# A change to a kernel

A Trainium2 kernel in raw Bass for eight cores. Each change is traced through the code before it is run; then its result is given, and at the end why.

## The inputs

From the reference program:

~~~python
D_MODEL = 2048
BATCH = 2
SEQ = 8192
DEPTH = 1
MIX_WIDTH = D_MODEL
HEAD_DIM = 128
POOL_WINDOWS = (2, 4, 8, 16)
N_POOL_GROUPS = len(POOL_WINDOWS)
POOL_WIDTH = MIX_WIDTH // 4
POOL_GROUP_DIM = POOL_WIDTH // N_POOL_GROUPS
ATTN_WIDTH = MIX_WIDTH - POOL_WIDTH
N_ATTN_HEADS = ATTN_WIDTH // HEAD_DIM
DILATION_PAIRS = ((128, 1), (512, 4), (2048, 16))
N_DIL_GROUPS = len(DILATION_PAIRS)
HEADS_PER_GROUP = N_ATTN_HEADS // N_DIL_GROUPS
BLOCK = 128
D_FF = ((8 * D_MODEL // 3 + 255) // 256) * 256
D_PLE = 256
NUM_BUCKETS = 32
MAX_EXACT = NUM_BUCKETS // 2
MAX_DISTANCE = 2048
EPS = 1e-6
NEG_INF = -1e30
IN_PROJ_WIDTH = POOL_WIDTH + 3 * ATTN_WIDTH
kernel_name = "hymba_pool_dilated_attn_swiglu_ple"
def setup_inputs(seed: int = 0) -> dict:
    key = jax.random.key(seed)
    ks = jax.random.split(key, 16)
    f32 = jnp.float32
    nrm = lambda k, shape, fan_in: jax.random.normal(k, shape, f32) * (fan_in ** -0.5)
    gain = lambda k, shape: 1.0 + 0.05 * jax.random.normal(k, shape, f32)
    return {
        "x": jax.random.normal(ks[0], (BATCH, SEQ, D_MODEL), f32),
        "p": jax.random.normal(ks[1], (DEPTH, BATCH, SEQ, D_PLE), f32),
        "rel_bias": 0.5 * jax.random.normal(ks[2], (NUM_BUCKETS, N_ATTN_HEADS), f32),
        "norm_mix_g": gain(ks[3], (DEPTH, D_MODEL)),
        "w_in": nrm(ks[4], (DEPTH, D_MODEL, IN_PROJ_WIDTH), D_MODEL),
        "pool_w": nrm(ks[5], (DEPTH, N_POOL_GROUPS, POOL_GROUP_DIM, POOL_GROUP_DIM), POOL_GROUP_DIM),
        "pool_scale": gain(ks[6], (DEPTH, POOL_WIDTH)),
        "w_out": nrm(ks[7], (DEPTH, MIX_WIDTH, D_MODEL), MIX_WIDTH),
        "norm_ffn_g": gain(ks[8], (DEPTH, D_MODEL)),
        "w_gate": nrm(ks[9], (DEPTH, D_MODEL, D_FF), D_MODEL),
        "w_up": nrm(ks[10], (DEPTH, D_MODEL, D_FF), D_MODEL),
        "w_down": nrm(ks[11], (DEPTH, D_FF, D_MODEL), D_FF),
        "norm_ple_g": gain(ks[12], (DEPTH, D_MODEL)),
        "w_ple_gate": nrm(ks[13], (DEPTH, D_MODEL, D_MODEL), D_MODEL),
        "w_ple_proj": nrm(ks[14], (DEPTH, D_PLE, D_MODEL), D_PLE),
        "final_norm_g": gain(ks[15], (D_MODEL,)),
    }
~~~

## The kernel

This version passes the check below. Parts that the changes do not touch are left out, as marked.

~~~python
import numpy as np
from contextlib import ExitStack
import concourse.bass as bass
import concourse.mybir as mybir
from concourse.bass_utils import run_bass_kernel_spmd
F32 = mybir.dt.float32
BF16 = mybir.dt.bfloat16
AF = mybir.ActivationFunctionType
ALU = mybir.AluOpType
NT = 2048
D = 2048
KC = 16
DFF = 5632
TT = 1024
EPS = 1e-6
QSCALE = float(128 ** -0.5)
NEG = -1e30
GD = (1, 4, 16)
NB = TT // 128
PARTS = ((0, 12), (12, 12), (24, 12), (36, 8))
G_FFN, G_PLE, G_FIN, G_MIX = range(4)
REGION = (1, 2, 3, 1, 0, 1, 2, 3)
RING3 = (0, 2, 3, 1)
def gate_order():
    units = [(2 * ap + e, b) for ap in range(2) for b in range(NB) for e in range(2)]
    order = []
    for n in range(len(units) + 2):
        if n < len(units):
            order.append(("pg",) + units[n])
        if n >= 2:
            order.append(("pp",) + units[n - 2])
    return order
GATES = gate_order()
class Signal:
    def __init__(self, nc, stack, name, counts):
        self.sem = stack.enter_context(nc.semaphore(name))
        self.value = 0
        self.at = counts.setdefault(name, {})
        self.counted = "end" in self.at
    def tick(self, event, by=1):
        self.value += by
        self.at[event] = self.value
        self.at["end"] = self.value
        return by
    def when(self, event="end"):
        return self.at[event] if self.counted else 1
# ... lines 47 to 55 left out
        for n, key in enumerate(groups):
# ... lines 57 to 61 left out
def head_groups(g, j):
    return [("K", g, j, c) for c in (4, 0, 1, 2, 3)] + [("Q", g, j, c) for c in range(4)]
# ... lines 64 to 76 left out
def spread(steps, slots):
    fill = {}
    for s, k in zip(steps, slots):
        fill.setdefault(k, []).append(s)
    return fill
def in_halves(steps):
    return [("H", s, part) for s in steps for part in range(2)]
def full_order():
    order = stream_order()
    order += [("Q", 2, 0, c) for c in range(4)]
    fill, extra = {}, {}
    for j in range(3):
        fill.update(spread(in_halves([("Q", 2, j + 1, c) for c in range(4)]), [8 * j + n for n in (0, 0, 1, 2, 3, 4, 5, 6)]))
    fill.update(spread(in_halves(head_groups(1, 0)), [24 + n for n in (0, 0, 1, 1, 2, 3, 3, 4, 4, 5, 6, 7, 7, 8, 9, 9, 10, 11)]))
    for j in range(4):
        extra[8 * j + 10] = [("ST", 2, j)]
    order += attention_order(2, fill, extra)
    order += [("V", 1, b) for b in range(20)]
    fill, extra = {}, {}
    for j in range(3):
        fill.update(spread(head_groups(1, j + 1), [8 * j + n for n in (0, 0, 1, 1, 2, 3, 4, 5, 6)]))
    fill.update(spread(head_groups(0, 0), (24, 25, 26, 27, 28, 31, 32, 33, 34)))
    for j in range(4):
        extra[8 * j + 10] = [("ST", 1, j)]
    order += attention_order(1, fill, extra)
    order += [("V", 0, b) for b in range(17)]
    fill, extra = {}, {}
    for j in range(3):
        fill.update(spread(head_groups(0, j + 1), [8 * j + n for n in (0, 0, 1, 1, 2, 3, 4, 5, 6)]))
    for j in range(4):
        extra.setdefault(8 * j + 10, []).append(("ST", 0, j))
        extra.setdefault(8 * j + 12, []).append(("FAC", j))
        for q in range(4):
            extra.setdefault(8 * j + 14 + q, []).append(("FB", j, q))
    pool = {
        24: [("UH",), ("U", 3, 0)], 25: [("U", 3, 1)], 26: [("U", 3, 2)], 27: [("U", 3, 3)],
        28: [("U", 2, 0), ("POST", 3, 0)], 29: [("POST", 3, 1), ("MIX", 3, 0)],
        30: [("U", 2, 1), ("POST", 3, 2), ("MIX", 3, 1)], 31: [("POST", 3, 3), ("MIX", 3, 2)],
        32: [("U", 2, 2), ("MIX", 3, 3)], 33: [("U", 2, 3)],
        34: [("U", 1, 0), ("POST", 2, 0)], 35: [("U", 1, 1), ("POST", 2, 1), ("MIX", 2, 0)],
        36: [("U", 1, 2), ("POST", 2, 2), ("MIX", 2, 1)], 37: [("U", 1, 3), ("POST", 2, 3), ("MIX", 2, 2)],
        38: [("U", 0, 0), ("MIX", 2, 3), ("POST", 1, 0)], 39: [("U", 0, 1), ("POST", 1, 1), ("MIX", 1, 0)],
        40: [("U", 0, 2), ("POST", 1, 2), ("MIX", 1, 1)], 41: [("U", 0, 3), ("POST", 1, 3), ("MIX", 1, 2)],
        42: [("MIX", 1, 3), ("POST", 0, 0), ("POST", 0, 1), ("MIX", 0, 0), ("POST", 0, 2), ("MIX", 0, 1),
             ("POST", 0, 3), ("MIX", 0, 2), ("MIX", 0, 3)],
    }
    for k in range(24, 36):
        fill.setdefault(k, []).extend(pool[k])
    order += attention_order(0, fill, extra)
    for k in range(36, 43):
        order += extra.get(k, [])
        order += pool[k]
    return order
def blocks_of(p):
    return 2 * p, 2 * p + 1
def key_tile(g, blk):
    return 2 * blk if g == 2 else blk // 4 * 5 + blk % 4 if g == 1 else blk
def value_tiles(g, blk):
    if g == 2:
        return blk, 16 + blk
    return key_tile(g, blk), key_tile(g, blk) + 1
def value_place(g, b):
    if g == 2:
        return b, b < 16, b % 16
    if g == 1:
        return (5 * b, True, b) if b < 4 else ((b - 4) // 4 * 5 + 1 + (b - 4) % 4, False, b - 4)
    return b, b == 0, b - 1
def build(counts):
    nc = bass.Bass("TRN2", target_bir_lowering=False)
    def din(name, shape):
        return nc.dram_tensor(name, shape, F32, kind="ExternalInput").ap()
    xh = din("xh", [2 * NT, D])
    pT_d = din("pT_in", [2, 128, NT])
    w_in = din("w_in", [D, 5120])
    w_out = din("w_out", [D, D])
    w_gate = din("w_gate", [D, DFF])
    w_up = din("w_up", [D, DFF])
    w_down = din("w_down", [DFF, D])
    w_pg = din("w_pg", [D, D])
    w_pp = din("w_pp", [256, D])
    poolw_d = din("poolw_in", [128, 4, 128])
    pscale_d = din("pscale_in", [128, 4])
    bias_d = din("bias_in", [3, 4, 128, 2, 256])
    rcnt_d = din("rcnt_in", [128, 4, 16])
    ident_d = din("identf_in", [128, 128])
    sel_d = din("sel_in", [32, 3, 128])
    gbc_d = din("gbc_in", [4, 128, D])
    out_d = nc.dram_tensor("out", [NT, D], F32, kind="ExternalOutput").ap()
    num_d = nc.dram_tensor("num_d", [2, 4, 128, NT], F32, kind="Internal").ap()
    stat_d = nc.dram_tensor("stat_d", [3, 4, 2, 16, 128], F32, kind="Internal").ap()
    f_d = nc.dram_tensor("f_d", [4, 9, NT], BF16, kind="Internal").ap()
    mix_d = nc.dram_tensor("mix_d", [KC, 128, NT], BF16, kind="Internal").ap()
    x_halo = xh[0:NT, :].rearrange("(i r) f -> i r f", r=16)
    x_own = xh[NT:2 * NT, :].rearrange("(i r) f -> i r f", r=16)
    out_own = out_d.rearrange("(i r) f -> i r f", r=16)
    def wview(w, r0, nk, c0, ncols):
        return w[r0:r0 + nk * 128, c0:c0 + ncols].rearrange("(k p) n -> p k n", p=128)
    with ExitStack() as st:
        def sb(stack, name, shape, dt):
            return stack.enter_context(nc.sbuf_tensor(name, shape, dt))
        def signal(name):
            return Signal(nc, st, name, counts)
        identf = sb(st, "identf", [128, 128], F32)
        identb = sb(st, "identb", [128, 128], BF16)
        sel = sb(st, "sel", [32, 3, 128], BF16)
        pscale = sb(st, "pscale", [128, 4], F32)
        minus_half = sb(st, "minus_half", [128, 1], F32)
        bank = [st.enter_context(nc.psum_tensor(f"bank{i}", [128, 512], F32)) for i in range(8)]
        wr = [None] * 4
        wr[0] = sb(st, "wr0", [128, 8192], BF16)
        with ExitStack() as sx:
            nums = [sb(sx, f"nums{i}", [128, 2, 512], F32) for i in range(2)]
            yb = sb(sx, "yb", [128, 3, 512], BF16)
            cal = sb(sx, "cal", [128, 2, 3, 128], F32)
            frow = [sb(sx, f"frow{i}", [32, 512], BF16) for i in range(2)]
        wr[1] = sb(st, "wr1", [128, 8192], BF16)
        with ExitStack() as sx:
            k2 = [sb(sx, f"k2_{j}", [128, 16, 2, 128], BF16) for j in range(2)]
        wr[2] = sb(st, "wr2", [128, 8192], BF16)
        with ExitStack() as sx:
            k2 += [sb(sx, f"k2_{j}", [128, 16, 2, 128], BF16) for j in (2, 3)]
        with ExitStack() as sx:
            u1 = sb(sx, "u1", [128, 16 + NT], F32)
            pooled = sb(sx, "pooled", [128, NT], BF16)
        wr[3] = sb(st, "wr3", [128, 8192], BF16)
        with ExitStack() as sx:
            xnT = sb(sx, "xnT", [128, KC, NT], BF16)
        h = sb(st, "h", [128, NB, D], F32)
        V = [None] * 3
        kb = [None] * 8
        x = [None] * 4
        with ExitStack() as sx:
            V[2] = sb(sx, "V2", [128, 32, 512], BF16)
        with ExitStack() as sx:
            sb(sx, "V2_halo", [128, 16, 512], BF16)
            x[2:4] = [sb(sx, f"x{i}", [128, D], F32) for i in (2, 3)]
        with ExitStack() as sx:
            V[1] = sb(sx, "V1", [128, 20, 512], BF16)
            kb[1] = kb[3] = sb(sx, "kb1", [128, 20 * 128], BF16)
        num0 = [None] * 2
        with ExitStack() as sx:
            V[0] = sb(sx, "V0", [128, 17, 512], BF16)
            kb[5] = kb[7] = sb(sx, "kb0", [128, 17 * 128], BF16)
            num0[0] = sb(sx, "num0", [128, NT], F32)
            split = sb(sx, "split", [128, 9, 128], BF16)
            low = sb(sx, "low", [128, 128], F32)
        hnT = sb(st, "hnT", [128, KC, TT], BF16)
        with ExitStack() as s2:
            with ExitStack() as sx:
                u0 = sb(sx, "u0", [128, 16 + NT], F32)
                pw = [sb(sx, f"pw{i}", [128, 528], F32) for i in range(2)]
                poolw = sb(sx, "poolw", [128, 4, 128], BF16)
                rcnt = sb(sx, "rcnt", [128, 4, 16], F32)
                t16 = sb(sx, "t16", [128, 16], F32)
# ... lines 231 to 246 left out
            P = [sb(s2, f"P{i}", [128, 512], BF16) for i in range(2)]
            PT = [sb(s2, f"PT{i}", [128, 512], BF16) for i in range(2)]
# ... lines 249 to 256 left out
        sg = [sb(st, f"sg{i}", [128, 512], F32) for i in range(3)]
        hb = [sb(st, f"hb{i}", [128, D], BF16) for i in range(2)]
        ss = sb(st, "ss", [128, 3, NB], F32)
        va = sb(st, "va", [128, 3, NB], F32)
        rs = sb(st, "rs", [128, 3, NB], F32)
        actv = act[:, :].rearrange("p (k n) -> p k n", k=12)
        pT = act[:, 8 * TT:10 * TT].rearrange("p (k n) -> p k n", k=2)
        wpp = [act[:, c0:c0 + D].rearrange("p (k n) -> p k n", k=2) for c0 in (10 * TT, 0)]
        const_sp = signal("const_sp")
        const_pool = signal("const_pool")
        const_dve = signal("const_dve")
        w_ld = [signal(f"w_ld{i}") for i in range(4)]
        x_in = [signal(f"x_in{i}") for i in range(4)]
        gmix_in = signal("gmix_in")
        mean_x = signal("mean_x")
        root_x = signal("root_x")
        hx_dve = signal("hx_dve")
        xT_act = signal("xT_act")
        xT_dve = signal("xT_dve")
        tail_pool = signal("tail_pool")
        fill = signal("fill")
        copy_act = signal("copy_act")
        copy_dve = signal("copy_dve")
        bm_in = [signal(f"bm_in{i}") for i in range(2)]
        bias_dve = signal("bias_dve")
        exp_act = signal("exp_act")
        pt_dve = signal("pt_dve")
        num_act = signal("num_act")
        num_out = [signal(f"num_out{i}") for i in range(4)]
        stat_out = signal("stat_out")
        fac_in = signal("fac_in")
        fac_dve = signal("fac_dve")
        fac_act = signal("fac_act")
        f_out = signal("f_out")
        frow_dve = signal("frow_dve")
        frow_in = [signal(f"frow_in{i}") for i in range(2)]
        nums_in = [signal(f"nums_in{i}") for i in range(2)]
        fin_dve = signal("fin_dve")
        y_out = signal("y_out")
        poolw_in = signal("poolw_in")
        rcnt_in = signal("rcnt_in")
        post_dve = signal("post_dve")
        mo_out = [signal(f"mo_out{i}") for i in range(2)]
        mix0_in = signal("mix0_in")
        end2 = [fill, copy_act, copy_dve, *bm_in, bias_dve, exp_act, pt_dve, num_act, *num_out, stat_out, fac_in,
                fac_dve, fac_act, f_out, *frow_in, *nums_in, fin_dve, y_out, poolw_in, rcnt_in, post_dve, *mo_out]
        wpp_in = signal("wpp_in")
        mix_in = [signal(f"mix_in{p}") for p in range(NB // 2)]
        h0_in = [signal(f"h0_in{a}") for a in range(4)]
        h_in = [signal(f"h_in{b}") for b in range(NB)]
        g_in = signal("g_in")
        p_in = signal("p_in")
        fill3 = signal("fill3")
        h_dve = signal("h_dve")
        mean_act = signal("mean_act")
        root_pool = signal("root_pool")
        gated_dve = signal("gated_dve")
        hb_dve = signal("hb_dve")
        hn_act = signal("hn_act")
        gate_act = signal("gate_act")
        prod_dve = signal("prod_dve")
        y_dve = signal("y_dve")
        o_out = [signal(f"o_out{i}") for i in range(2)]
        order = full_order()
        steps = [s[1] if s[0] == "H" else s for s in order if s[0] != "H" or s[2] == 1]
        pair_no = {s[1:]: n for n, s in enumerate(s for s in order if s[0] == "S")}
        head_no = {(g, j): (2 - g) * 4 + j for g in range(3) for j in range(4)}
        pool_no = {c: n for n, c in enumerate((3, 2, 1, 0))}
        last_pv = ("PV", 0, 3, 7)
        slot_of = {("K", 2): 0, ("V", 2): 1, ("Q", 2): 0, ("K", 1): 1, ("Q", 1): 2, ("V", 1): 0, ("K", 0): 3,
                   ("Q", 0): 0, ("V", 0): 1, ("U",): 2}
        def slab_of(s):
            return ("U",) if s[0] in ("U", "UH") else s[:2]
        def copier(s):
            if s[0] in ("Q", "U", "UH", "MIX"):
                return copy_act
            if s[0] == "ST":
                return copy_dve
            return copy_act if s[-1] % 2 == 0 else copy_dve
        last_copy = {}
        for s in steps:
            if s[0] in ("K", "Q", "V"):
                last_copy[(copier(s),) + (s[:2] if s[0] == "V" else s[:3])] = s
        def out_order(tt):
            if tt == 0:
                first = [(a, b) for a in range(2) for b in range(NB)]
            else:
                first = [(a, b) for b in range(NB) for a in range(2)]
            return first + [(a, b) for b in range(NB) for a in (2, 3)]
        slabs, groups3 = [], []
        for tt in range(NT // TT):
            slabs += [("out", tt, a) for a in range(4)]
            groups3 += [("out", tt, a, b) for a, b in out_order(tt)]
            for q, (f0, nf) in enumerate(PARTS):
                for fl in range(f0, f0 + nf):
                    if fl % 4 == 0:
                        slabs += [("g", tt, fl // 4), ("u", tt, fl // 4)]
                    groups3 += [(kind, tt, fl, s) for s in range(2) for kind in ("g", "u")]
                for ap in range(2):
                    slabs += [("dn", tt, q, 2 * ap + e) for e in range(2)]
                    groups3 += [("dn", tt, q, 2 * ap + e, b) for b in range(NB) for e in range(2)]
            slabs += [("pg", tt, a) for a in range(4)]
            groups3 += [(kind, tt, a, b) for kind, a, b in GATES]
        slab_no = {key: n for n, key in enumerate(slabs)}
        slab_last = {}
        for key in groups3:
            if key[0] in ("out", "pg"):
                slab_last[key[:3]] = key
            elif key[0] == "dn":
                slab_last[key[:4]] = key
            elif key[0] in ("g", "u"):
                slab_last[(key[0], key[1], key[2] // 4)] = key
        units = [key for key in groups3 if key[0] in ("g", "pg")]
        unit_no = {key: n for n, key in enumerate(units)}
        def freed3(key):
            if key[0] in ("out", "dn"):
                return h_dve, key
            if key[0] in ("g", "pg"):
                return gate_act, key
            return (prod_dve, key) if key[0] == "u" else (gated_dve, key)
        def unit_end(unit):
            return (prod_dve, ("u",) + unit[1:]) if unit[0] == "g" else (h_dve, unit)
        place, before, reader = {}, {}, {}
        def put(key, n, sig, event):
            place[key] = n
            before[key] = reader.get(n)
            reader[n] = (sig, event)
# ... lines 384 to 408 left out
        for n, key in enumerate(groups3):
            put(key, n % 6, *freed3(key))
        def bank3(key):
            return bank[place[key]]
        def query_place(g, j, c):
            buf = qb[head_no[g, j] % 2][:, :]
            if g == 2:
                return buf.rearrange("p (r i) -> p r i", r=16)[:, :, 32 * c:32 * c + 32]
            if g == 1:
                return buf.rearrange("p (r b a i) -> p r b a i", r=4, b=4, a=4)[:, :, c, :, :]
            return buf.rearrange("p (b r i) -> p b r i", b=16, r=16)[:, 4 * c:4 * c + 4, :, :]
        def query_source(g, src):
            if g == 2:
                return src.rearrange("p (i r) -> p r i", r=16)
            if g == 1:
                return src.rearrange("p (i a r) -> p r a i", a=4, r=4)
            return src.rearrange("p (b i r) -> p b r i", b=4, r=16)
        def keys_of(g, j):
            return k2[j][:, :, :, :].rearrange("p r h i -> p (r h i)") if g == 2 else kb[head_no[g, j] - 4]
        def key_place(g, j, c):
            if g == 2:
                if c < 4:
                    return k2[j][:, 4 * c:4 * c + 4, 0, :]
                return k2[j][:, :, 1, 32 * (c - 4):32 * (c - 4) + 32]
            buf = kb[head_no[g, j] - 4]
            at = 0 if c == 4 else 1 + c
            if g == 1:
                return buf[:, :].rearrange("p (r b i) -> p r b i", r=4, b=5)[:, :, at, :]
            return buf[:, 0:128] if c == 4 else buf[:, 128 + 512 * c:640 + 512 * c]
        def key_source(g, c, src):
            if g == 2:
                return src.rearrange("p (r i) -> p r i", r=4) if c < 4 else src.rearrange("p (i r) -> p r i", r=16)
            if g == 1:
                return src.rearrange("p (i r) -> p r i", r=4)
            return src[:, 0:128] if c == 4 else src
        def sums_place(g, j, t):
            if g == 2:
                return numq[t % 4][:, :]
            if g == 1:
                return numq[t % 4][:, :].rearrange("p (a b i) -> p a b i", a=4, b=4)
            return num0[j % 2][:, :].rearrange("p (r b i) -> p r b i", r=16, i=8)[:, :, 4 * t:4 * t + 4, :]
        def sums_source(g, src):
            if g == 2:
                return src
            if g == 1:
                return src.rearrange("p (b a i) -> p a b i", a=4, b=4)
            return src.rearrange("p (b r i) -> p r b i", b=4, r=16)
        def tensor_program():
# ... lines 457 to 459 left out
            def group(key):
                if before[key]:
                    sig, event = before[key]
                    pe.wait_ge(sig.sem, sig.when(event))
                return bank[place[key]]
            def slab(s):
                key = slab_of(s)
                if key not in seen:
                    pe.wait_ge(w_ld[slot_of[key]].sem, w_ld[slot_of[key]].when(key))
                    seen.add(key)
                return wr[slot_of[key]][:, :].rearrange("p (k n) -> p k n", k=KC)
            def copied(kind, g, j=None):
                key = (kind, g) if j is None else (kind, g, j)
                for sig in (copy_act, copy_dve):
                    if (sig,) + key in last_copy:
                        pe.wait_ge(sig.sem, sig.when(last_copy[(sig,) + key]))
            def turned_x(n):
                pe.wait_ge(xT_act.sem, xT_act.when(n))
                pe.wait_ge(xT_dve.sem, xT_dve.when(n))
# ... lines 479 to 600 left out
            def slab3(key):
                n = slab_no[key]
                landed = w_ld[RING3[n % 4]]
                pe.wait_ge(landed.sem, landed.when(key))
                return wr[RING3[n % 4]]
            def by_token(key, src, b, wv, nk):
                bk = group(key)
                for kk in range(nk):
                    t = pe.matmul(bk[:, :], src[:, kk, :], wv[:, kk, :], start=(kk == 0), stop=(kk == nk - 1))
                t.then_inc(fill3.sem, fill3.tick(key))
            turned = [(pt_dve, "end"), (num_act, "end")]
            def turn(kind, tt, b):
                pe.wait_ge(hb_dve.sem, hb_dve.when((kind, tt, b)))
                for half in range(2):
                    for sig, event in turned[-2:]:
                        pe.wait_ge(sig.sem, sig.when(event))
                    bv = bank[6 + half][:, :].bitcast(BF16)
                    for k in range(8):
                        c = (8 * half + k) * 128
                        t = pe.transpose(bv[:, k * 128:(k + 1) * 128], hb[b % 2][:, c:c + 128], identb[:])
                    t.then_inc(fill3.sem, fill3.tick((kind, tt, b, half)))
                turned.append((hn_act, (kind, tt, b, 1)))
            for tt in range(NT // TT):
# ... lines 624 to 635 left out
                for q, (f0, nf) in enumerate(PARTS):
                    for fl in range(f0, f0 + nf):
                        for s in range(2):
                            if fl == 0:
                                pe.wait_ge(hn_act.sem, hn_act.when(("F", tt, 4 * s + 3, 1)))
                            for kind in ("g", "u"):
# ... lines 642 to 648 left out
                                if fl == 0 and s == 0:
                                    turn("F", tt, 6 if kind == "g" else 7)
                    for ap in range(2):
                        for b in range(NB):
                            for a in (2 * ap, 2 * ap + 1):
                                wv = slab3(("dn", tt, q, a))[:, 0:nf * 512].rearrange("p (a b) -> p a b", a=nf)
                                if a == 0 and b % 4 == 0:
                                    pe.wait_ge(prod_dve.sem, prod_dve.when(("u", tt, f0 + nf - 1, b // 4)))
                                by_token(("dn", tt, q, a, b), actv[:, :, b * 128:(b + 1) * 128], b, wv, nf)
                            if q == 3 and ap == 1 and b >= 2:
                                turn("P", tt, b - 2)
                for kind, a, b in GATES:
# ... lines 661 to 674 left out
        def scalar_program():
            sc = nc.scalar
            def mean_of_x(n):
                c = n // 4
                if c in (3, 5, 6, 7):
                    old = {3: 0, 5: 3, 6: 1, 7: 2}[c]
                    sc.wait_ge(fill.sem, fill.when(("V", 2, 4 * old + 3)))
                    sc.wait_ge(tail_pool.sem, tail_pool.when(4 * old + 3))
                sc.wait_ge(x_in[n % 4].sem, x_in[n % 4].when(n))
                c0 = REGION[c] * 512 + n % 4 * 128
                sc.activation(xnT[:, :, c0:c0 + 128], x[n % 4][:, :].rearrange("p (k n) -> p k n", k=KC), AF.Square,
                              scale=float(D ** -0.5), accum_out=ssx[:, n:n + 1]
                              ).then_inc(mean_x.sem, mean_x.tick(n))
# ... lines 688 to 769 left out
            def mean(kind, n, tt, b, after):
                sc.wait_ge(h_dve.sem, h_dve.when(after))
                if kind != "F" and b < 2:
                    sc.wait_ge(fill3.sem, fill3.when(("F" if kind == "P" else "P", tt, 6 + b, 1)))
                elif kind != "Y" and b >= 2:
                    sc.wait_ge(fill3.sem, fill3.when((kind, tt, b - 2, 1)))
                if mean_act.value:
                    sc.wait_ge(mean_act.sem, mean_act.value)
                sc.activation(hb[b % 2][:], h[:, b, :], AF.Square, scale=float(D ** -0.5),
                              accum_out=ss[:, n, b:b + 1]).then_inc(mean_act.sem, mean_act.tick((kind, tt, b)))
            def copy_turned(kind, tt, b):
                for half in range(2):
                    sc.wait_ge(fill3.sem, fill3.when((kind, tt, b, half)))
                    sc.copy(hnT[:, 8 * half:8 * half + 8, b * 128:(b + 1) * 128],
                            bank[6 + half][:, :].bitcast(BF16).rearrange("p (k n) -> p k n", k=8)
                            ).then_inc(hn_act.sem, hn_act.tick((kind, tt, b, half)))
            def nonlinear(key, func):
                u = unit_no[key]
                if u >= 3:
                    sig, event = unit_end(units[u - 3])
                    sc.wait_ge(sig.sem, sig.when(event))
                sc.wait_ge(fill3.sem, fill3.when(key))
                sc.activation(sg[u % 3][:], bank3(key)[:, :], func).then_inc(gate_act.sem, gate_act.tick(key))
            for s in end2:
                sc.wait_ge(s.sem, s.when())
            for tt in range(NT // TT):
# ... lines 796 to 806 left out
                for b in range(NB):
                    mean("P", 1, tt, b, ("dn", tt, 3, 3, b))
                    if b >= 2:
                        copy_turned("P", tt, b - 2)
                for ap in range(2):
                    for b in range(NB):
                        for e in range(2):
                            nonlinear(("pg", tt, 2 * ap + e, b), AF.Sigmoid)
                            if ap == 0 and b == 0:
                                copy_turned("P", tt, 6 + e)
                        if ap == 1 and b >= 1:
                            mean("Y", 2, tt, b - 1, ("pg", tt, 3, b - 1))
                mean("Y", 2, tt, NB - 1, ("pg", tt, 3, NB - 1))
        def vector_program():
            ve = nc.vector
            ve.memset(minus_half[:], -0.5).then_inc(const_dve.sem, const_dve.tick("all"))
            def normed_x(n):
                if n == 0:
                    ve.wait_ge(gmix_in.sem, gmix_in.when())
                else:
                    ve.wait_ge(fill.sem, fill.when(("T", n - 1, 1)))
                ve.wait_ge(root_x.sem, root_x.when(n))
                ve.scalar_tensor_tensor(out=hx[:], in0=x[n % 4][:], scalar=rsx[:, n:n + 1], in1=gmix[:],
                                        op0=ALU.mult, op1=ALU.mult).then_inc(hx_dve.sem, hx_dve.tick(n))
            normed_x(0)
            for s in steps:
# ... lines 833 to 850 left out
                elif s[0] == "S":
# ... lines 852 to 857 left out
                    some = bm[m % 2][:, :, :]
                    if g == 2 or p % (2 if g == 1 else 8):
                        v = 0 if g == 2 else 1
                        some = bm[m % 2][:, v:v + 1, :].broadcast_to((128, 2, 256))
# ... lines 862 to 881 left out
                elif s[0] == "FAC":
                    j = s[1]
                    def step(name):
                        return fac_dve.tick((j, name))
                    def done(name):
                        ve.wait_ge(fac_dve.sem, fac_dve.when((j, name)))
# ... lines 888 to 891 left out
                    ve.wait_ge(fac_in.sem, fac_in.when((j, "end")))
                    ve.tensor_tensor(out=lo, in0=neg[:, 0, :], in1=neg[:, 1, :], op=ALU.min
                                     ).then_inc(fac_dve.sem, step("min2"))
                    done("min2")
                    ve.tensor_tensor(out=lo, in0=lo, in1=neg[:, 2, :], op=ALU.min
                                     ).then_inc(fac_dve.sem, step("min3"))
                    done("min3")
# ... lines 899 to 951 left out
                    def step(name):
                        return post_dve.tick((c, q, name))
                    def done(name):
                        ve.wait_ge(post_dve.sem, post_dve.when((c, q, name)))
# ... lines 956 to 984 left out
                if s == ("V", 0, 16):
                    ve.wait_ge(fill.sem, fill.when(s))
                    for i in range(2):
                        t = ve.memset(frow[i][:, :], 0.0)
                    t.then_inc(frow_dve.sem, frow_dve.tick("all"))
            def add(key, a, b):
                hv = h[:, b, a * 512:(a + 1) * 512]
                ve.wait_ge(fill3.sem, fill3.when(key))
                ve.tensor_tensor(out=hv, in0=bank3(key)[:, :], in1=hv, op=ALU.add
                                 ).then_inc(h_dve.sem, h_dve.tick(key))
            def normed(kind, n, tt, b):
                if b == 0:
                    ve.wait_ge(g_in.sem, g_in.when((kind, tt)))
                ve.wait_ge(root_pool.sem, root_pool.when((kind, tt, b)))
                ve.scalar_tensor_tensor(out=hb[b % 2][:], in0=h[:, b, :], scalar=rs[:, n, b:b + 1], in1=gbc[:],
                                        op0=ALU.mult, op1=ALU.mult).then_inc(hb_dve.sem, hb_dve.tick((kind, tt, b)))
            def output(tt, b):
                if b == 0:
                    ve.wait_ge(g_in.sem, g_in.when(("Y", tt)))
                ve.wait_ge(root_pool.sem, root_pool.when(("Y", tt, b)))
                ve.scalar_tensor_tensor(out=h[:, b, :], in0=h[:, b, :], scalar=rs[:, 2, b:b + 1], in1=gbc[:],
                                        op0=ALU.mult, op1=ALU.mult).then_inc(y_dve.sem, y_dve.tick((tt, b)))
            for tt in range(NT // TT):
# ... lines 1008 to 1016 left out
                for q, (f0, nf) in enumerate(PARTS):
# ... lines 1018 to 1025 left out
                    ve.wait_ge(h_dve.sem, h_dve.value)
                    for ap in range(2):
                        for b in range(NB):
                            for a in (2 * ap, 2 * ap + 1):
                                add(("dn", tt, q, a, b), a, b)
                            if q == 3 and ap == 1 and b >= 1:
                                normed("P", 1, tt, b - 1)
                normed("P", 1, tt, NB - 1)
                for ap in range(2):
                    for b in range(NB):
                        for a in (2 * ap, 2 * ap + 1):
                            kg, kp = ("pg", tt, a, b), ("pp", tt, a, b)
                            t = sg[unit_no[kg] % 3]
# ... lines 1039 to 1044 left out
                            ve.tensor_tensor(out=hv, in0=t[:], in1=hv, op=ALU.add
                                             ).then_inc(h_dve.sem, h_dve.tick(kg))
                        if ap == 1 and b >= 2:
                            output(tt, b - 2)
                output(tt, NB - 2)
                output(tt, NB - 1)
        def pool_program():
            po = nc.gpsimd
            def load_in(key, *waits):
                for sig, event in waits:
                    po.wait_ge(sig.sem, sig.when(event))
                c0 = 0 if key == ("U",) else 512 * (1 + "QKV".index(key[0]) * 3 + key[1])
                landed = w_ld[slot_of[key]]
                po.dma_start(out=wr[slot_of[key]][:, :].rearrange("p (k n) -> p k n", k=KC),
                             in_=wview(w_in, 0, KC, c0, 512)).then_inc(landed.sem, landed.tick(key, 16))
            po.dma_start(out=identb[:], in_=ident_d).then_inc(const_pool.sem, const_pool.tick("i", 16))
            load_in(("V", 2))
            load_in(("K", 2))
            po.wait_ge(const_dve.sem, const_dve.when())
            def tail(n):
                c0 = REGION[n // 4] * 512 + n % 4 * 128
                po.wait_ge(xT_act.sem, xT_act.when(n))
                po.wait_ge(xT_dve.sem, xT_dve.when(n))
                po.tensor_copy(xnH[:, :, n:512:16], xnT[:, :, c0 + 96:c0 + 128]
                               ).then_inc(tail_pool.sem, tail_pool.tick(n))
            for n in range(32):
                po.wait_ge(mean_x.sem, mean_x.when(n))
                po.tensor_scalar(vax[:, n:n + 1], ssx[:, n:n + 1], EPS, None, ALU.add
                                 ).then_inc(root_x.sem, root_x.tick(("+", n)))
                po.wait_ge(root_x.sem, root_x.when(("+", n)))
                po.tensor_tensor(out=rsx[:, n:n + 1], in0=vax[:, n:n + 1], in1=minus_half[:], op=ALU.pow
                                 ).then_inc(root_x.sem, root_x.tick(n))
                if 3 <= n < 19:
                    tail(n - 3)
            po.wait_ge(const_pool.sem, const_pool.when("i"))
            po.dma_start(out=sel[:], in_=sel_d).then_inc(const_pool.sem, const_pool.tick("s", 16))
            load_in(("Q", 2), (fill, ("K", 2, 3, 7)))
            load_in(("K", 1), (fill, ("V", 2, 31)))
            load_in(("Q", 1), (fill, ("S", 2, 1, 7)))
            load_in(("V", 1), (fill, ("Q", 2, 3, 3)))
            load_in(("K", 0), (fill, ("S", 2, 3, 7)))
            load_in(("Q", 0), (fill, ("V", 1, 19)))
            load_in(("V", 0), (fill, ("K", 1, 3, 3)))
            load_in(("U",), (fill, ("Q", 1, 3, 3)))
            def load_wpp(tt, half):
                po.dma_start(out=wpp[half], in_=wview(w_pp, 0, 2, half * TT, TT)
                             ).then_inc(wpp_in.sem, wpp_in.tick((tt, half), 16))
            def roots(kind, n, tt):
                for b in range(NB):
                    po.wait_ge(mean_act.sem, mean_act.when((kind, tt, b)))
                    po.tensor_scalar(va[:, n, b:b + 1], ss[:, n, b:b + 1], EPS, None, ALU.add
                                     ).then_inc(root_pool.sem, root_pool.tick(("+", kind, tt, b)))
                    po.wait_ge(root_pool.sem, root_pool.when(("+", kind, tt, b)))
                    po.tensor_tensor(out=rs[:, n, b:b + 1], in0=va[:, n, b:b + 1], in1=minus_half[:], op=ALU.pow
                                     ).then_inc(root_pool.sem, root_pool.tick((kind, tt, b)))
            for n, key in enumerate(slabs):
                slot = RING3[n % 4]
                if key == ("g", key[1], 1):
                    roots("F", 0, key[1])
                elif key == ("pg", key[1], 2):
                    roots("P", 1, key[1])
                elif key == ("out", 1, 2):
                    roots("Y", 2, 0)
                if n == 0:
                    po.wait_ge(fill.sem, fill.when(("Q", 0, 3, 3)))
                elif n == 1:
                    po.wait_ge(fill.sem, fill.when(("U", 0, 3)))
                elif n == 2:
                    po.wait_ge(fill.sem, fill.when(("MIX", 0, 3)))
                    po.wait_ge(post_dve.sem, post_dve.when((0, 3)))
                elif n == 3:
                    po.wait_ge(fin_dve.sem, fin_dve.when((3, 3, 2)))
                    po.wait_ge(y_out.sem, y_out.when((3, 3)))
                else:
                    po.wait_ge(fill3.sem, fill3.when(slab_last[slabs[n - 4]]))
                landed, tt = w_ld[slot], key[1]
                if key[0] == "out":
                    src, nk = wview(w_out, 0, KC, key[2] * 512, 512), KC
                elif key[0] == "g":
                    src, nk = wview(w_gate, 0, KC, key[2] * 512, 512), KC
                elif key[0] == "u":
                    src, nk = wview(w_up, 0, KC, key[2] * 512, 512), KC
                elif key[0] == "dn":
                    f0, nk = PARTS[key[2]]
                    src = wview(w_down, f0 * 128, nk, key[3] * 512, 512)
                else:
                    src, nk = wview(w_pg, 0, KC, key[2] * 512, 512), KC
                if key == ("dn", tt, 3, 1):
                    po.wait_ge(fill3.sem, fill3.when(("dn", tt, 2, 3, NB - 1)))
                    po.dma_start(out=pT, in_=pT_d[:, :, tt * TT:(tt + 1) * TT].rearrange("k p n -> p k n")
                                 ).then_inc(p_in.sem, p_in.tick(tt, 16))
                    load_wpp(tt, 0)
                if key == ("pg", tt, 2):
                    po.wait_ge(fill3.sem, fill3.when(("dn", tt, 3, 3, NB - 1)))
                    load_wpp(tt, 1)
                po.dma_start(out=wr[slot][:, 0:nk * 512].rearrange("p (a b) -> p a b", a=nk), in_=src
                             ).then_inc(landed.sem, landed.tick(key, 16))
                if n == 0:
                    po.wait_ge(fill.sem, fill.when(("UH",)))
                    po.dma_start(out=poolw[:], in_=poolw_d).then_inc(poolw_in.sem, poolw_in.tick("all", 16))
                if n < 4:
                    po.wait_ge(fill.sem, fill.when(("U", 0, 3)))
                    po.dma_start(out=h[:, :, n * 512:(n + 1) * 512], in_=x_own[:, 0:NB, n * 512:(n + 1) * 512]
                                 ).then_inc(h0_in[n].sem, h0_in[n].tick("all", 16))
                if n == 3:
                    for s in end2:
                        po.wait_ge(s.sem, s.when())
            roots("Y", 2, NT // TT - 1)
        def sync_program():
            sy = nc.sync
            def load_x(n):
                if n >= 4:
                    sy.wait_ge(hx_dve.sem, hx_dve.when(n - 4))
                src = x_halo[:, n, :] if n < 16 else xh[n * 128:(n + 1) * 128, :]
                sy.dma_start(out=x[n % 4][:], in_=src).then_inc(x_in[n % 4].sem, x_in[n % 4].tick(n, 16))
            load_x(0)
            sy.dma_start(out=gmix[:], in_=gbc_d[G_MIX]).then_inc(gmix_in.sem, gmix_in.tick("all", 16))
            for n in range(1, 4):
                load_x(n)
            sy.dma_start(out=identf[:], in_=ident_d).then_inc(const_sp.sem, const_sp.tick("i", 16))
            sy.dma_start(out=pscale[:], in_=pscale_d).then_inc(const_sp.sem, const_sp.tick("p", 16))
            for n in range(4, 32):
                load_x(n)
            heads = sorted(head_no, key=lambda gj: head_no[gj])
            def load_bm(m):
                g, j = heads[m]
                if m < 2:
                    sy.wait_ge(fill.sem, fill.when(("T", 31, 1)))
                else:
                    sy.wait_ge(bias_dve.sem, bias_dve.when(pair_no[heads[m - 2] + (7,)]))
                sy.dma_start(out=bm[m % 2][:], in_=bias_d[g, j]).then_inc(bm_in[m % 2].sem, bm_in[m % 2].tick(m, 16))
            def load_sums(j, q):
                if (j, q) >= (0, 2):
                    prev = (j, q - 2) if q >= 2 else (j - 1, q + 2)
                    sy.wait_ge(fin_dve.sem, fin_dve.when(prev + (2,)))
                sy.dma_start(out=nums[q % 2][:], in_=num_d[:, j, :, q * 512:(q + 1) * 512].rearrange("g p n -> p g n")
                             ).then_inc(nums_in[q % 2].sem, nums_in[q % 2].tick((j, q), 16))
                sy.dma_start(out=frow[q % 2][0:9, :], in_=f_d[j, :, q * 512:(q + 1) * 512]
                             ).then_inc(frow_in[q % 2].sem, frow_in[q % 2].tick((j, q), 16))
            load_bm(0)
            load_bm(1)
            for s in steps:
                if s[0] == "PV" and s[1] > 0 and s[3] % 2 == 1:
                    _, g, j, p = s
                    t4 = p // 2
                    sy.wait_ge(num_act.sem, num_act.when((g, j, t4)))
                    if g == 2:
                        dst, src = num_d[0, j][:, t4 * 512:(t4 + 1) * 512], numq[t4][:, :]
                    else:
                        dst = num_d[1, j].rearrange("p (a r i) -> p a r i", a=4, r=4)[:, :, t4, :]
                        src = numq[t4][:, :].rearrange("p (a n) -> p a n", a=4)
                    sy.dma_start(out=dst, in_=src).then_inc(num_out[t4].sem, num_out[t4].tick(head_no[g, j], 16))
                elif s[0] == "ST":
                    _, g, j = s
                    m = head_no[g, j]
                    sy.wait_ge(copy_dve.sem, copy_dve.when(s))
                    sy.dma_start(out=stat_d[g, j].rearrange("s b n -> (s b) n"), in_=stT[:, :]
                                 ).then_inc(stat_out.sem, stat_out.tick(m, 16))
                    if m + 2 < 12:
# ... lines 1204 to 1215 left out
                    for e in range(2):
                        tiles = stat_d[1, j, e].rearrange("(r b) (a i) -> a r b i", r=4, a=4)
                        for a in range(4):
                            parts.append((cal[4 * a:4 * a + 4, e, 1, :].rearrange("p (b i) -> p b i", b=4), tiles[a]))
                        parts.append((cal[0:16, e, 0, :].rearrange("p (b i) -> p b i", b=16),
                                      stat_d[0, j, e].rearrange("b (r i) -> r b i", r=16)))
                    for n, (dst, src) in enumerate(parts):
                        sy.dma_start(out=dst, in_=src).then_inc(fac_in.sem, fac_in.tick((j, n), 16))
                    fac_in.at[(j, "end")] = fac_in.value
                    sy.wait_ge(fac_dve.sem, fac_dve.when((j, "end")))
                    sy.dma_start(out=f_d[j].rearrange("k (r i) -> r k i", r=16), in_=split[0:16, :, :]
                                 ).then_inc(f_out.sem, f_out.tick(j, 16))
                    sy.wait_ge(f_out.sem, f_out.when(j))
                    load_sums(j, 0)
                    load_sums(j, 1)
                    if j == 3:
                        sy.wait_ge(fill.sem, fill.when(last_pv))
                        sy.wait_ge(fin_dve.sem, fin_dve.when((2, 3, 2)))
                        sy.wait_ge(y_out.sem, y_out.when((2, 3)))
                        for g in range(3):
                            k = 4 + 4 * g
                            sy.dma_start(out=hnT[:, k:k + 3, :], in_=mix_d[k:k + 3, :, 0:TT].rearrange("k p n -> p k n")
                                         ).then_inc(mix0_in.sem, mix0_in.tick(g, 16))
                elif s[0] == "FB":
                    _, j, q = s
                    if not (j == 3 and q < 2):
                        sy.wait_ge(fin_dve.sem, fin_dve.when((j, q, 2)))
                        sy.dma_start(out=mix_d[4:16].rearrange("(g j) p n -> j p g n", j=4)[j, :, :, q * 512:(q + 1) * 512],
                                     in_=yb[:, :, :]).then_inc(y_out.sem, y_out.tick((j, q), 16))
                    if q < 2:
                        load_sums(j, q + 2)
                elif s == ("UH",):
                    sy.wait_ge(fill.sem, fill.when(s))
                    sy.dma_start(out=rcnt[:], in_=rcnt_d).then_inc(rcnt_in.sem, rcnt_in.tick("all", 16))
                elif s[0] == "MIX" and s[2] == 3:
                    c = s[1]
                    m = pool_no[c] % 2
                    sy.wait_ge(copy_act.sem, copy_act.when(s))
                    r0 = TT if pool_no[c] >= 2 else 0
                    sy.dma_start(out=mix_d[c][:, r0:NT], in_=mo[m][:, r0:NT]
                                 ).then_inc(mo_out[m].sem, mo_out[m].tick(c, 16))
                    if c == 2:
                        for c in (3, 2):
                            sy.wait_ge(mo_out[pool_no[c] % 2].sem, mo_out[pool_no[c] % 2].when(c))
                        sy.dma_start(out=hnT[:, 2:4, :], in_=mix_d[2:4, :, 0:TT].rearrange("k p n -> p k n")
                                     ).then_inc(mix0_in.sem, mix0_in.tick("pool", 16))
            for s in end2:
                sy.wait_ge(s.sem, s.when())
            def load_h(tt, b):
                sy.dma_start(out=h[:, b, :], in_=x_own[:, tt * NB + b, :]).then_inc(h_in[b].sem, h_in[b].tick(tt, 16))
            def load_mix(tt, pair):
                c0 = tt * TT + pair * 256
                sy.wait_ge(fill3.sem, fill3.when(("pg", tt - 1, 3, 2 * pair + 1)))
                sy.dma_start(out=hnT[:, :, pair * 256:(pair + 1) * 256],
                             in_=mix_d[:, :, c0:c0 + 256].rearrange("k p n -> p k n")
                             ).then_inc(mix_in[pair].sem, mix_in[pair].tick(tt, 16))
            def load_gain(n, event):
                sy.dma_start(out=gbc[:], in_=gbc_d[n]).then_inc(g_in.sem, g_in.tick(event, 16))
            for tt in range(NT // TT):
                if tt:
                    sy.wait_ge(y_dve.sem, y_dve.when((tt - 1, NB - 1)))
                load_gain(G_FFN, ("F", tt))
                sy.wait_ge(hb_dve.sem, hb_dve.when(("F", tt, NB - 1)))
                load_gain(G_PLE, ("P", tt))
                sy.wait_ge(hb_dve.sem, hb_dve.when(("P", tt, NB - 1)))
                load_gain(G_FIN, ("Y", tt))
                for b in range(NB):
                    if tt + 1 < NT // TT and b in (0, 1, 3, 5):
                        load_mix(tt + 1, (b + 1) // 2)
                    sy.wait_ge(y_dve.sem, y_dve.when((tt, b)))
                    sy.dma_start(out=out_own[:, tt * NB + b, :], in_=h[:, b, :]
                                 ).then_inc(o_out[b % 2].sem, o_out[b % 2].tick((tt, b), 16))
                    if b >= 1 and tt + 1 < NT // TT:
                        sy.wait_ge(o_out[(b - 1) % 2].sem, o_out[(b - 1) % 2].when((tt, b - 1)))
                        load_h(tt + 1, b - 1)
                if tt + 1 < NT // TT:
                    sy.wait_ge(o_out[(NB - 1) % 2].sem, o_out[(NB - 1) % 2].when((tt, NB - 1)))
                    load_h(tt + 1, NB - 1)
            for s in o_out:
                sy.wait_ge(s.sem, s.when())
        tensor_program()
        scalar_program()
        vector_program()
        pool_program()
        sync_program()
    return nc
def _bucket(n):
    n = np.asarray(n, dtype=np.int32)
    nf = np.maximum(n, 1).astype(np.float32)
    large = 16 + (np.log(nf / np.float32(16)) / np.float32(np.log(2048 / 16)) * np.float32(16)).astype(np.int32)
    large = np.minimum(large, 31)
    return np.where(n < 16, n, large)
def _positions(g):
    p = np.arange(128)
    if g == 2:
        return p
    return 4 * (p % 32) + p // 32 if g == 1 else 16 * (p % 8) + p // 8
def _host_inputs(inp):
    f = lambda a: np.ascontiguousarray(np.asarray(a, dtype=np.float32))
    x = f(inp["x"])
    p = f(inp["p"])[0]
    rel_bias = f(inp["rel_bias"])
    poolw = np.ascontiguousarray(f(inp["pool_w"])[0].transpose(1, 0, 2))
    bias = np.zeros((2, 3, 4, 128, 2, 256), np.float32)
    for g in range(3):
        pos = _positions(g)
        ki = np.arange(256)[None, :]
        off = pos[:, None] + 128 - ki
        valid = (off >= 0) & (off <= 128)
        bk = _bucket(np.maximum(off, 0) * GD[g])
        for j in range(4):
            tb = np.where(valid, rel_bias[bk, 4 * g + j], np.float32(NEG))
            bias[:, g, j] = tb[:, None, :]
            bias[0, g, j, :, 0, 0:128] = NEG
    sel = np.zeros((32, 3, 128), np.float32)
    for k in range(9):
        sel[k, k % 3] = 1.0
    common = {
        "w_in": f(inp["w_in"])[0], "w_out": f(inp["w_out"])[0], "w_gate": f(inp["w_gate"])[0],
        "w_up": f(inp["w_up"])[0], "w_down": f(inp["w_down"])[0], "w_pg": f(inp["w_ple_gate"])[0],
        "w_pp": f(inp["w_ple_proj"])[0], "poolw_in": poolw, "identf_in": np.eye(128, dtype=np.float32), "sel_in": sel,
        "pscale_in": np.ascontiguousarray(f(inp["pool_scale"])[0].reshape(4, 128).T),
        "gbc_in": np.ascontiguousarray(np.broadcast_to(np.stack([
            f(inp["norm_ffn_g"])[0], f(inp["norm_ple_g"])[0], f(inp["final_norm_g"]), f(inp["norm_mix_g"])[0],
        ])[:, None, :], (4, 128, D))),
# ... lines 1341 to 1359 left out
_NC_CACHE = {}
def _get_nc():
    if "nc" not in _NC_CACHE:
        counts = {}
        build(counts)
        _NC_CACHE["nc"] = build(counts)
    return _NC_CACHE["nc"]
def kernel(**inputs):
    maps = _host_inputs(inputs)
    nc = _get_nc()
    res = run_bass_kernel_spmd(nc, maps, core_ids=list(range(8)))
    out = np.zeros((2, 4 * NT, D), np.float32)
    for c in range(8):
        b, qd = c // 4, c % 4
        out[b, qd * NT:(qd + 1) * NT] = np.asarray(res.results[c]["out"], dtype=np.float32)
    return out
~~~

## The check

Each version is built for the chip and then run in the instruction-level simulator with its race detector on. The run must end, and the outputs must be finite and agree with the reference within bounds. A version can fail by a data race, a semaphore race, a deadlock, NaN or inf, wrong values, a read of memory that it has not written, or a refusal by the build. The simulator fills memory that was never written with NaN and refuses most reads of bytes that still belong to an earlier tile.

## Change 1, to the kernel above

~~~diff
--- before.py
+++ after.py
@@ -165,6 +165,7 @@
     num_d = nc.dram_tensor("num_d", [2, 4, 128, NT], F32, kind="Internal").ap()
     stat_d = nc.dram_tensor("stat_d", [3, 4, 2, 16, 128], F32, kind="Internal").ap()
     f_d = nc.dram_tensor("f_d", [4, 9, NT], BF16, kind="Internal").ap()
+    wo_d = nc.dram_tensor("wo_d", [4, 128, 8192], BF16, kind="Internal").ap()
     mix_d = nc.dram_tensor("mix_d", [KC, 128, NT], BF16, kind="Internal").ap()
     x_halo = xh[0:NT, :].rearrange("(i r) f -> i r f", r=16)
     x_own = xh[NT:2 * NT, :].rearrange("(i r) f -> i r f", r=16)
@@ -316,6 +317,7 @@
         gate_act = signal("gate_act")
         prod_dve = signal("prod_dve")
         y_dve = signal("y_dve")
+        wo_out = signal("wo_out")
         o_out = [signal(f"o_out{i}") for i in range(2)]
         order = full_order()
         steps = [s[1] if s[0] == "H" else s for s in order if s[0] != "H" or s[2] == 1]
@@ -1118,6 +1120,8 @@
                 else:
                     po.wait_ge(fill3.sem, fill3.when(slab_last[slabs[n - 4]]))
                 landed, tt = w_ld[slot], key[1]
+                if n in (4, 5, 6, 7) or key == ("out", 1, 0):
+                    po.wait_ge(wo_out.sem, wo_out.when(min(n - 4, 3)))
                 if key[0] == "out":
                     src, nk = wview(w_out, 0, KC, key[2] * 512, 512), KC
                 elif key[0] == "g":
@@ -1137,8 +1141,11 @@
                 if key == ("pg", tt, 2):
                     po.wait_ge(fill3.sem, fill3.when(("dn", tt, 3, 3, NB - 1)))
                     load_wpp(tt, 1)
-                po.dma_start(out=wr[slot][:, 0:nk * 512].rearrange("p (a b) -> p a b", a=nk), in_=src
-                             ).then_inc(landed.sem, landed.tick(key, 16))
+                if key[0] == "out" and tt:
+                    po.dma_start(out=wr[slot][:, :], in_=wo_d[key[2]]).then_inc(landed.sem, landed.tick(key, 16))
+                else:
+                    po.dma_start(out=wr[slot][:, 0:nk * 512].rearrange("p (a b) -> p a b", a=nk), in_=src
+                                 ).then_inc(landed.sem, landed.tick(key, 16))
                 if n == 0:
                     po.wait_ge(fill.sem, fill.when(("UH",)))
                     po.dma_start(out=poolw[:], in_=poolw_d).then_inc(poolw_in.sem, poolw_in.tick("all", 16))
@@ -1275,6 +1282,11 @@
                 if tt:
                     sy.wait_ge(y_dve.sem, y_dve.when((tt - 1, NB - 1)))
                 load_gain(G_FFN, ("F", tt))
+                if tt == 0:
+                    for a in range(4):
+                        landed = w_ld[RING3[a]]
+                        sy.wait_ge(landed.sem, landed.when(("out", 0, a)))
+                        sy.dma_start(out=wo_d[a], in_=wr[RING3[a]][:, :]).then_inc(wo_out.sem, wo_out.tick(a, 16))
                 sy.wait_ge(hb_dve.sem, hb_dve.when(("F", tt, NB - 1)))
                 load_gain(G_PLE, ("P", tt))
                 sy.wait_ge(hb_dve.sem, hb_dve.when(("P", tt, NB - 1)))
~~~

### Trace

1. The hunks, in order.
   - New DRAM tensor `wo_d`, `[4, 128, 8192]` BF16, Internal.
   - New semaphore `wo_out`, one for all four pieces.
   - Pool loop: for slabs 4 to 7 and for `("out", 1, 0)`, a wait on `wo_out` at event `min(n - 4, 3)`.
   - Pool loop: for `out` slabs with `tt` = 1 the load reads `wo_d[key[2]]` into the whole of `wr[slot]`. Otherwise the old load stays.
   - Sync, at `tt == 0`: after `load_gain(G_FFN, ...)`, four rounds of wait on `w_ld[RING3[a]]`, then a store of `wr[RING3[a]]` to `wo_d[a]` with `wo_out.tick(a, 16)`.

2. Shapes and legality. `wr[i]` is `[128, 8192]` BF16, and `wo_d[a]` is `[128, 8192]` BF16, so the stores and the reloads move equal bytes with no cast. The Sync queue may therefore issue the store, and Pool the reload. An `out` slab has nk = 16, and 16 * 512 = 8192, so the old load fills every column before the store. The layout `(a b)` is flat along the partition and comes back the same. SBUF does not grow, and 4 * 128 * 8192 * 2 = 8 MiB is added in DRAM. Nothing is refused here.

3. Are the stored bytes the right ones? `slabs[0..3]` are `("out", 0, 0..3)`, in slots `RING3` = 0, 2, 3, 1. The Sync loop uses `RING3[a]` for a = 0..3, with `landed.when(("out", 0, a))`. The key is the one that Pool ticks at `landed.tick(key, 16)`. The next tick on that slot's `w_ld` is slab n = 4 + a, which Pool issues only after the `wo_out` wait and the `fill3` wait. The load wait is sound provided the `wo_out` wait means what its event name says, which step 6 takes up.

4. Can the new waits deadlock? Pool issues slabs 0 to 3, then at n == 3 waits for `end2`, then at n = 4 waits `fill3` and `wo_out` >= 16. Sync waits for the same `end2`, issues the F gain, then waits on loads that Pool issued before n = 4. No store waits for anything that Pool does at n >= 4. PE reads the slabs without needing the store. The four stores total 64 and the largest wait is 64, reached at n = 7 and again at `("out", 1, 0)`. `wo_out` events 0 to 3 are integers that the first build records, so `when` finds them in the second. No cycle appears. The part of the Sync program left out lies earlier than this loop.

5. The read back at `tt` = 1. Pool waits `wo_out` >= 64 before `("out", 1, 0)`, and the later `out` slabs follow on the same queue. 64 is the full total of all four stores, so all have landed. The reloaded slot is also guarded by `fill3` at `slab_last[slabs[n - 4]]`. The DRAM read is closed by that total.

6. Now the intermediate values. Sync's instructions are: wait `w_ld[0]`, store 0 (+16); wait `w_ld[2]`, store 1 (+16); wait `w_ld[3]`, store 2 (+16); wait `w_ld[1]`, store 3 (+16). Is store 0 complete before store 1 is issued? No line between them waits on `wo_out`; the waits are only for loads. By n = 4 all four loads have been issued, and PE has consumed slab 0 (`fill3` at `("out", 0, 0, 7)`), while nothing forces any store to have ended. All four stores can therefore be in flight when Pool tests `wo_out` >= 16.

7. What does 16 mean then? The Trainium skill page "DMA: Bandwidth & Descriptors" says that a DMA's 16 increments come from engines finishing independently, that completion is not FIFO per issuing engine, and that two DMAs in flight sharing one semaphore can let the earlier one's wait pass early. It asks for one semaphore per in-flight slot. Here 16 can be made of 15 increments of store 0 and one of store 1, or of store 1 entirely. The wait for event 0 can be met by different increments.

8. Consequence of an early pass: Pool at n = 4 issues `("g", 0, 0)` into `wr[0]` while store 0 may still be reading `wr[0]`. That is a write after read with no other order, since `fill3` covers only PE's reads. The same holds at n = 5 (32, `wr[2]`) and n = 6 (48, `wr[3]`). At n = 7, 64 is the full count and is safe. So the ambiguous wait is the root, and the memory conflict on `wr` follows from it.

9. Could another edge order the stores before the ambiguity matters? Store 1 waits for load 1, and load 1 waits for `fill` events of the first phase, which know nothing of store 0. Sync's next wait, on `hb_dve` for F, comes after all four stores. In time store 0 may well finish first, but that is schedule, not order. Nearby stores avoid the pattern: `o_out` has two semaphores, and `o_out[(b - 1) % 2]` is waited on before store b + 1 reuses it.

10. Remaining places. The gain load on `g_in` precedes the stores and has its own semaphore. PE reading `wr` while a store reads it is two reads. `wo_out` is not in Sync's final waits, but Pool's wait for 64 covers its completion.

11. Weighing. Shapes, contents, deadlock and the reread close. The intermediate waits at 16, 32 and 48 on a semaphore shared by four unordered stores do not close. A detector that follows increments should report this semaphore race first, ahead of the data race on `wr` that it permits. The remaining doubt is whether the detector treats stores of one queue as finishing in order.

Verdict before the run: it fails with a semaphore race (chance of passing: 20 in 100).

### Result

The version failed with a semaphore race.

~~~text
SemaphoreRace: Pool (I-24236) waits for semaphore $178 wo_out >= 16, which can be met by SP (I-24986) (incremented it to 16) and also by SP (I-24992) (incremented it to 64): on hardware the wait may pass after either.
~~~

## Trying a fix

Steps 6 and 7 found it. Pool's wait for `wo_out` >= 16 is event 0. SP I-24986 (16) is store 0 and I-24992 (64) is store 3, both possibly in flight. The waits for 32 and 48 share the slip, so each store needs its own semaphore.

~~~diff
--- before.py
+++ after.py
@@ -318,5 +318,5 @@
         prod_dve = signal("prod_dve")
         y_dve = signal("y_dve")
-        wo_out = signal("wo_out")
+        wo_out = [signal(f"wo_out{a}") for a in range(4)]
         o_out = [signal(f"o_out{i}") for i in range(2)]
         order = full_order()
@@ -1122,5 +1122,5 @@
                 landed, tt = w_ld[slot], key[1]
                 if n in (4, 5, 6, 7) or key == ("out", 1, 0):
-                    po.wait_ge(wo_out.sem, wo_out.when(min(n - 4, 3)))
+                    po.wait_ge(wo_out[min(n - 4, 3)].sem, wo_out[min(n - 4, 3)].when())
                 if key[0] == "out":
                     src, nk = wview(w_out, 0, KC, key[2] * 512, 512), KC
@@ -1287,5 +1287,5 @@
                         landed = w_ld[RING3[a]]
                         sy.wait_ge(landed.sem, landed.when(("out", 0, a)))
-                        sy.dma_start(out=wo_d[a], in_=wr[RING3[a]][:, :]).then_inc(wo_out.sem, wo_out.tick(a, 16))
+                        sy.dma_start(out=wo_d[a], in_=wr[RING3[a]][:, :]).then_inc(wo_out[a].sem, wo_out[a].tick(a, 16))
                 sy.wait_ge(hb_dve.sem, hb_dve.when(("F", tt, NB - 1)))
                 load_gain(G_PLE, ("P", tt))
~~~

Each semaphore receives one store's 16 increments, so every Pool wait names one store and guards its `wr` slot. By n = 7 Pool has waited for all four, which orders the reloads from `wo_d`. The next `w_ld` increments also follow Sync's load waits. Three more semaphores stay below 256 by the number $178. The remaining risk is a second fault in the reload path that the first one hid. Chance of passing: 93 in 100.

The patched version passed the check.

The pass confirms the cause: with one semaphore per store, the race is gone. The patched version was not run on a chip. The patch cures the fault and keeps the four stores unordered among themselves. "every Pool wait names one store and guards its `wr` slot" is false for the fifth wait, at `("out", 1, 0)`: it repeats the wait on `wo_out[3]`, store 3 read `wr[1]`, and that slab loads `wr[3]`. That wait is redundant. "so each store needs its own semaphore" is too strict: with the one semaphore, a wait for the full 64 at n = 4 would also be sound, though slab 4 would then wait for all four stores.

## Why change 1 failed

The rule is in the Trainium skill's DMA page, and the message applies it: completion is not FIFO per issuing engine, and DMAs in flight that share a semaphore can fill each other's count. Before the change only PE read these slots, so `fill3` was enough. By that page a chip could be harmed too: slot 0 could be rewritten while store 0 still reads it. That damage was not run.

The trace in hindsight. The forecast before the first run was right, and steps 6 and 7 decided it. Step 3 leaves the meaning of the `wo_out` wait to step 6, and says so. One side remark in step 9 is too broad: `o_out[(b - 1) % 2]` is waited on before store b + 1 only at `tt` = 0, because the line tests `tt + 1 < NT // TT`. At `tt` = 1 the output stores that share an `o_out` semaphore are not waited on one by one, and only the closing loop waits, for the full total. The verdict does not rest on that remark. The early overwrite of `wr` in step 8 follows from the same wait, and the patched version showed no further fault. The result settles the doubt in step 11: for this wait on `wo_out` the detector does not take the four stores on one queue as finishing in order. Step 4 relied on the Sync lines left out only in saying that they precede the loop.

To carry over. When several DMAs are issued without waiting on each other and share a semaphore, check each wait for increments that it does not count. Such an increment is safe if it is ordered after the wait, or after the increments that the wait counts. If it is ordered after neither, the wait cannot tell which DMA finished. Then give each DMA its own semaphore, wait for one DMA before issuing the next, or wait for the total of all that may be in flight.
